# A change to a kernel

A Trainium2 kernel in Tile. Each change is traced through the code before it is run; then its result is given, and at the end why.

## The inputs

From the reference program:

~~~python
D_MODEL = 1024
BATCH = 1
SEQ = 256
DEPTH = 2
PL_DIM = 256
EPS = 1e-6
A_WIDTH = 512
A_GROUPS = 8
CONV_W = 3
SB_HEADS = 8
SB_HEAD_DIM = 64
SB_WIDTH = SB_HEADS * SB_HEAD_DIM
Q_BLOCK = 128
IN_EVEN = 3 * A_WIDTH + 3 * SB_WIDTH
MIX_EVEN = A_WIDTH + SB_WIDTH
C_WIDTH = 2048
C_GROUPS = 8
C_GROUP_DIM = C_WIDTH // C_GROUPS
CHUNK = 128
N_GROUPS = 4
EXP_PER_GROUP = 8
N_EXPERTS = N_GROUPS * EXP_PER_GROUP
TOP_K = 2
D_EXPERT = 256
N_EVEN = (DEPTH + 1) // 2
N_ODD = DEPTH // 2
kernel_name = "hybrid_conv_stickbreak_gmlp_hmoe"
_drawn_inputs = setup_inputs
def setup_inputs(seed: int = 0) -> dict:
    key = jax.random.key(seed)
    ks = jax.random.split(key, 24)
    D = D_MODEL
    return {
        "x": _nrm(ks[0], (BATCH, SEQ, D), 1.0),
        "p": _nrm(ks[1], (DEPTH, BATCH, SEQ, PL_DIM), 1.0),
        "norm_mix": _gain(ks[2], (DEPTH, D)),
        "norm_ffn": _gain(ks[3], (DEPTH, D)),
        "norm_pl": _gain(ks[4], (DEPTH, D)),
        "final_norm": _gain(ks[5], (D,)),
        "w_in_even": _nrm(ks[6], (N_EVEN, D, IN_EVEN), D ** -0.5),
        "conv_w_even": _nrm(ks[7], (N_EVEN, CONV_W, A_WIDTH), CONV_W ** -0.5),
        "w_out_even": _nrm(ks[8], (N_EVEN, MIX_EVEN, D), MIX_EVEN ** -0.5),
        "w_in_odd": _nrm(ks[9], (N_ODD, D, 2 * C_WIDTH), D ** -0.5),
        "g_v_odd": _gain(ks[10], (N_ODD, C_WIDTH)),
        "w_s_odd": _nrm(ks[11], (N_ODD, C_GROUPS, CHUNK, CHUNK), CHUNK ** -0.5),
        "b_s_odd": 1.0 + _nrm(ks[12], (N_ODD, C_GROUPS, CHUNK), 0.02),
        "w_out_odd": _nrm(ks[13], (N_ODD, C_WIDTH, D), C_WIDTH ** -0.5),
        "router_c": _nrm(ks[14], (DEPTH, D, N_GROUPS), D ** -0.5),
        "router_c_b": _nrm(ks[15], (DEPTH, N_GROUPS), 0.01),
        "router_f": _nrm(ks[16], (DEPTH, D, N_EXPERTS), D ** -0.5),
        "router_f_b": _nrm(ks[17], (DEPTH, N_EXPERTS), 0.01),
        "moe_w1": _nrm(ks[18], (DEPTH, N_EXPERTS, D, D_EXPERT), D ** -0.5),
        "moe_w3": _nrm(ks[19], (DEPTH, N_EXPERTS, D, D_EXPERT), D ** -0.5),
        "moe_w2": _nrm(ks[20], (DEPTH, N_EXPERTS, D_EXPERT, D), D_EXPERT ** -0.5),
        "w_pe": _nrm(ks[21], (DEPTH, PL_DIM, D), PL_DIM ** -0.5),
        "w_pg": _nrm(ks[22], (DEPTH, D, D), D ** -0.5),
    }
def setup_inputs(seed=0):
    import zlib
    import numpy as np
    out = dict(_drawn_inputs(seed))
    spreads = {}
    factors = {'norm_pl': 34.405,
     'final_norm': 7.271,
     'g_v_odd': 25.588,
     'b_s_odd': 17.959,
     'router_c_b': 24.66,
     'router_f_b': 3.669}
    for name, (base, spread) in spreads.items():
        noise = np.random.default_rng([zlib.crc32(name.encode()), seed]).standard_normal(out[name].shape)
        drawn = base * np.exp(spread * noise) if base else spread * noise
        out[name] = __import__('jax').numpy.asarray(drawn.astype(out[name].dtype))
    for name, factor in factors.items():
        out[name] = (out[name] * factor).astype(out[name].dtype)
    return out
~~~

## The kernel

This version passes the check below. Parts that the changes do not touch are left out, as marked.

~~~python
from contextlib import ExitStack
import concourse.bass as bass
import concourse.tile as tile
from concourse import mybir
from concourse.bass import ds
F32 = mybir.dt.float32
F32R = mybir.dt.float32r
BF16 = mybir.dt.bfloat16
I32 = mybir.dt.int32
AF = mybir.ActivationFunctionType
ALU = mybir.AluOpType
AX = mybir.AxisListType
P = 128
T = 256
D = 1024
KD = 8
EPS = 1e-6
NG = 4
EPG = 8
NQ = 8
CAP = 32
NE = 32
# ... lines 23 to 32 stand in the diff
AHEAD = 2
OVER_AT = 5
REST_AT = 3
WARM = 28
GAP_WARM = 40
PE_AT = 4
ALIGN = 64
FFN_C, PL_C, MIX_C, NCOL = 28, 44, 60, 68
EVEN_ENG = "aadaad"
def body(tc, x, p, norm_mix, norm_ffn, norm_pl, final_norm,
# ... lines 43 to 49 left out
    cp = ctx.enter_context(tc.tile_pool(name="cp", bufs=1))
    rawp = ctx.enter_context(tc.tile_pool(name="rawp", bufs=BUFS))
    ap_ = ctx.enter_context(tc.tile_pool(name="actp", bufs=2))
    sp_ = ctx.enter_context(tc.tile_pool(name="smallp", bufs=2))
    pp = ctx.enter_context(tc.tile_pool(name="pp", bufs=2, space=bass.MemoryType.PSUM))
    def f(a):
        return a.bitcast(F32)
    def psum(name, tag="mm", dt=F32):
        n = 1024 if tag == "y" else 512
# ... lines 59 to 65 stand in the diff
            views.append(t[:, o:o + w])
# ... lines 67 to 74 stand in the diff
    loads, units = [], []
    pos = {"load": 0, "split": 0, "take": 0, "hold": HOLD[0]}
    raws = {}
    done = {}
    def add_unit(srcs, eng="a", pieces=None, col=None):
        loads.append(srcs)
        width = sum(src.shape[1] * src.shape[2] for src, _ in srcs)
        units.append((width, eng, pieces or max(MIX_PIECES, len(srcs)), col))
    def emit_loads():
        while (pos["load"] < len(loads)
               and len(raws) + 2 * len(done) + 1 + SPARE + pos["hold"] <= BUFS):
            i = pos["load"]
            raw = rawp.tile([P, 2048], F32, name="raw", tag="raw")
            for src, o in loads[i]:
                a, b = src.shape[1], src.shape[2]
                nc.sync.dma_start(raw[:, o:o + a * b].rearrange("p (a b) -> p a b", b=b), src)
            raws[i] = raw
            pos["load"] += 1
    def split_pieces(i, apart=False):
        width, eng, pieces, col = units[i]
        wh = rawp.tile([P, 2048], F32R, name="wh", tag="raw")
        wl = rawp.tile([P, 2048], F32R, name="wl", tag="raw")
        raw = raws.pop(i)
        done[i] = (wh, wl)
        def hi(j):
            c = slice(j * width // pieces, (j + 1) * width // pieces)
            if col is not None:
                nc.scalar.activation(wh[:, c], raw[:, c], AF.Copy, scale=cols[:, col + j:col + j + 1])
            elif eng == "a":
                nc.scalar.copy(wh[:, c], raw[:, c])
            else:
                nc.vector.tensor_copy(wh[:, c], raw[:, c])
        def lo(j):
            c = slice(j * width // pieces, (j + 1) * width // pieces)
            if col is not None:
                nc.vector.scalar_tensor_tensor(wl[:, c], raw[:, c], cols[:, col + j:col + j + 1],
                                               f(wh[:, c]), op0=ALU.mult, op1=ALU.subtract)
            else:
                nc.vector.tensor_tensor(wl[:, c], raw[:, c], f(wh[:, c]), op=ALU.subtract)
# ... lines 114 to 119 left out
    def ahead(n=None, between=None):
        while pos["split"] < min(pos["take"] + (AHEAD if n is None else n), len(units)):
            if units[pos["split"]][1] is None:
                pos["split"] += 1
                continue
            for i, pc in enumerate(split_pieces(pos["split"])):
# ... lines 126 to 129 left out
            pos["split"] += 1
# ... lines 131 to 133 left out
    def take(b, defer=False, keep=False):
        i = pos["take"]
        ahead(1 if defer else AHEAD + 1)
        pos["take"] += 1
# ... lines 138 to 142 left out
    def take_raw(n, b):
        first = pos["take"]
        pos["take"] += n
        pos["split"] = max(pos["split"], pos["take"])
# ... lines 147 to 153 left out
    def col_chunk(w, c0, parts=1, **kw):
        v = w[:, c0:c0 + 256].rearrange("(k p) n -> p k n", p=P)
        n = KD // parts
# ... lines 157 to 167 left out
    def moe_units(li):
# ... lines 169 to 171 left out
        for q in range(NQ):
            four(moe_w1, q, KD)
# ... lines 174 to 177 left out
            four(moe_w3, q, KD)
# ... lines 179 to 212 left out
    h = cp.tile([P, 2, D], F32, name="h")
    grows = act("grows", [8, P])
    rows = act("rows", [NCOL, P])
    nc.sync.dma_start(h[:, 0], x[0, 0:P, :])
    nc.sync.dma_start(grows, norm_mix[0].rearrange("(j c) -> j c", c=P))
    nc.sync.dma_start(h[:, 1], x[0, P:T, :])
    emit_loads()
    ones_b = cp.tile([P, P], BF16, name="ones_b")
    nc.vector.memset(ones_b, 1.0)
    mhalf = cp.tile([P, 2], F32, name="mhalf")
    nc.vector.memset(mhalf, -0.5)
    pone = small("pone", [P, 1])
    nc.vector.memset(pone, 1.0)
    nc.gpsimd.tensor_tensor(pone, pone, mhalf[:, 0:1], op=ALU.pow)
    jp = act("jp", [P, P])
    nc.gpsimd.iota(jp, pattern=[[1, P]], base=0, channel_multiplier=-1,
                   allow_small_or_imprecise_dtypes=True)
    ident = cp.tile([P, P], F32, name="ident")
    nc.vector.tensor_scalar(ident, jp, 0.0, None, op0=ALU.is_equal)
    ident_b = cp.tile([P, P], BF16, name="ident_b")
# ... lines 233 to 246 stand in the diff
    own = cp.tile([P, 2, EPG], F32, name="own")
    nc.gpsimd.iota(own, pattern=[[-4 * CAP, 2], [CAP, EPG]], base=0, channel_multiplier=-1,
                   allow_small_or_imprecise_dtypes=True)
    low = small("low", [P, 2, EPG])
    nc.vector.tensor_scalar(low, own, float(-CAP), None, op0=ALU.is_gt)
    nc.vector.scalar_tensor_tensor(own, own, 0.0, low, op0=ALU.is_le, op1=ALU.mult)
    thr = cp.tile([P, 8, 8], F32, name="thr")
    nc.gpsimd.iota(thr, pattern=[[-1, 8], [1, 8]], base=0, channel_multiplier=0,
                   allow_small_or_imprecise_dtypes=True)
    nc.vector.tensor_scalar(thr, thr, 0.0, -1e-37, op0=ALU.is_lt, op1=ALU.mult)
    for c0, g in ((FFN_C, norm_ffn), (PL_C, norm_pl), (MIX_C, norm_mix[1:2, :])):
        n = 8 * g.shape[0]
        nc.gpsimd.dma_start(rows[c0:c0 + n, :], g.rearrange("l (j c) -> (l j) c", c=P))
    gffn = cp.tile([P, 2, KD], F32, name="gffn")
    nc.gpsimd.dma_start(gffn, norm_ffn.rearrange("l (p k) -> p l k", k=KD))
    cp.tile([P, ALIGN // 4], F32, name="pad")
    nc.gpsimd.dma_start(rows[0:12, :], conv_w_even[0].rearrange("i (j c) -> (i j) c", c=P))
    nc.gpsimd.dma_start(rows[12:28, :], g_v_odd[0].rearrange("(j c) -> j c", c=P))
    gcols = cp.tile([P, 8], F32, name="gcols")
    cols = cp.tile([P, NCOL], F32, name="cols")
    conv_c, gv_c = 0, 12
    def make_cols(dst, src, n, warm=0):
        tpc = psum("tpc", "tp")
        for _ in range(warm):
            nc.tensor.matmul(tpc[:, 128:256], ones_b, ones_b, start=True, stop=True)
        nc.tensor.transpose(tpc[:, 0:n], src, ident[0:n, 0:n])
        nc.vector.tensor_copy(dst, tpc[:, 0:n])
    def router_operands(li):
        wr = cp.tile([P, KD, 36], F32, name=f"wr{li}", tag="wr")
        nc.gpsimd.dma_start(wr[:, :, 0:NG], router_c[li].rearrange("(k p) n -> p k n", p=P))
        nc.gpsimd.dma_start(wr[:, :, NG:36], router_f[li].rearrange("(k p) n -> p k n", p=P))
        br = cp.tile([P, 36], F32, name=f"br{li}", tag="br", bufs=2)
# ... lines 279 to 281 left out
    class Norm:
        def __init__(self):
            self.ss = small("ss", [P, 2, 2])
            self.r = None
        def square(self, tt, n):
            c = slice(n * 512, (n + 1) * 512)
            junk = act("junk", [P, 512], BF16)
            nc.scalar.activation(junk, h[:, tt, c], AF.Square, scale=1.0 / 32.0,
                                 accum_out=self.ss[:, tt, n:n + 1])
        def rstd(self, tts=(0, 1)):
            if self.r is None:
                self.r = small("rstd", [P, 2])
            s = slice(tts[0], tts[-1] + 1)
            rstd_of(self.r[:, s], self.ss[:, s, 0], self.ss[:, s, 1])
            return self.r
        def rows(self):
            ps = psum("rb", "tp")
            for tt in range(2):
                nc.tensor.transpose(ps[:, tt * P:(tt + 1) * P],
                                    self.r[:, tt:tt + 1].to_broadcast([P, P]), ident)
            rb = act("rbc", [P, T])
            nc.vector.tensor_copy(rb, ps[:, 0:T])
            return rb
    def rstd_of(r, a, b):
        e = small("msq", [P, 2])[:, 0:a.shape[1]]
        nc.vector.scalar_tensor_tensor(e, a, EPS, b, op0=ALU.add, op1=ALU.add)
        nc.gpsimd.tensor_tensor(r, e, mhalf[:, 0:a.shape[1]], op=ALU.pow)
    def turned(tt, n):
        tp = psum("tp", "tp")
        for j in range(4):
            k = 4 * n + j
            nc.tensor.transpose(tp[:, j * P:(j + 1) * P], h[:, tt, k * P:(k + 1) * P], ident)
        return tp.rearrange("p (k t) -> p k t", t=P)
    def turn(tt, n, hi, lo, col=None):
        tv = turned(tt, n)
        dh = hi[:, 4 * n:4 * n + 4, tt * P:(tt + 1) * P]
        if col is not None:
            xt = big("xt", [P, 4, P])
            g = cols[:, col + 4 * n:col + 4 * n + 4].unsqueeze(2).to_broadcast([P, 4, P])
# ... lines 321 to 327 left out
    def proj_cols(xH, xL, first=False):
# ... lines 329 to 331 left out
        for c in range(2):
            s = slice(c * P, (c + 1) * P)
            o = ps[:, c * T:(c + 1) * T]
            seqs.append([[(o, w[:, k, s], xx[:, k, :]) for k in range(KD)]
                         for w, xx in ((wh, xH), (wh, xL), (wl, xH))])
        if first:
            seq = [m for i in range(3) for k in range(KD) for m in (seqs[0][i][k], seqs[1][i][k])]
        else:
            seq = [m for c in range(2) for i in range(3) for m in seqs[c][i]]
        for i, (o, w, xx) in enumerate(seq):
            st = i == 0 or (not first and i == 3 * KD)
            nc.tensor.matmul(o, w, xx, start=st, stop=True if first else i % (3 * KD) == 3 * KD - 1,
                             skip_group_check=first)
        return ps.rearrange("p (c t) -> p c t", t=T)
    def proj_rows(xH, xL, tag="mm", hook=None, mid=None):
        pss = [psum("pr", tag)[:, 0:512] for _ in range(2)]
# ... lines 348 to 356 left out
    def rows_part(ps, xH, xL, wh, wl, i, tt, c, between=None):
# ... lines 358 to 360 left out
    def out_acc(ps, ys, first, last, after=None, more=0):
        ahead(1 if last else AHEAD + 1 + more)
        wh, wl = take(D, True)
        for n in range(2):
            c = slice(n * 512, (n + 1) * 512)
            for tt in range(2):
                s = slice(tt * P, (tt + 1) * P)
                mm3(ps[tt][:, c], [(yH[:, s], yL[:, s]) for yH, yL in ys],
# ... lines 369 to 371 left out
    def add_h(ps, tt, n):
        c = slice(n * 512, (n + 1) * 512)
        nc.vector.tensor_tensor(h[:, tt, c], h[:, tt, c], ps, op=ALU.add)
# ... lines 375 to 377 left out
    def permuted(xc, tt):
        nc.scalar.copy(xc[:, tt], h[:, tt, :].rearrange("t (p k) -> t k p", k=KD))
    def finish_mixer(li, ops, ys, nxt, wr):
        pos["hold"] = MOE_HOLD[0]
        g = cols[:, FFN_C + 8 * li:FFN_C + 8 * li + 8].unsqueeze(2).to_broadcast([P, KD, 36])
        nc.vector.tensor_tensor(wr, wr, g, op=ALU.mult)
        hT = big("hT", [P, KD, T])
        lps = psum("lps", "mm")
        def logits(tt, n):
            for k in range(4 * n, 4 * n + 4):
                nc.tensor.matmul(lps[:, tt * 64:tt * 64 + 36], hT[:, k, tt * P:(tt + 1) * P],
                                 wr[:, k, :], start=(tt == 0 and k == 0), stop=True,
                                 skip_group_check=True)
        def after(tt, n):
            add_h(ops[tt][:, n * 512:(n + 1) * 512], tt, n)
            if n == 0 or tt == 0:
                nxt.square(tt, n)
            if (tt, n) == (0, 1):
                turn_plain(0, 0, hT)
# ... lines 397 to 402 stand in the diff
        nxt.rstd()
        logits(0, 0)
        turn_plain(1, 1, hT)
        xc = big("xc", [P, 2, KD, P])
        for tt in range(2):
            permuted(xc, tt)
        logits(1, 0)
# ... lines 410 to 412 left out
        for _ in range(GAP_WARM):
            nc.tensor.matmul(wps[:, 0:P], ones_b, ones_b, start=True, stop=True)
        return lps, xc
    def bt(a):
        return a.unsqueeze(1).to_broadcast([P, 2, T])
    def even_mixer(norm, late_loads):
        xH = big("xTH", [P, KD, T], F32R)
        xL = big("xTL", [P, KD, T], F32R)
        nc.scalar.activation(small("warm", [P, 1]), mhalf[:, 0:1], AF.Square)
        make_cols(gcols, grows, 8, WARM)
        xps = [psum("xps", t)[:, 0:512].rearrange("p (k a t) -> p k a t", a=2, t=P)
               for t in ("y", "y", "tp", "tp")]
        for tt in range(2):
            for k in range(KD):
                nc.tensor.transpose(xps[k // 2][:, k % 2, tt, :], h[:, tt, k * P:(k + 1) * P],
                                    ident)
        first = split_pieces(0, apart=True)
        pos["split"] = 1
        def view(a):
            return a.rearrange("p (a t) -> p a t", t=P)
        for n in range(2):
            norm.square(0, n)
        for k in range(KD):
# ... lines 436 to 453 stand in the diff
        make_cols(cols, rows, NCOL)
        rb = norm.rows()
        nc.vector.scalar_tensor_tensor(qk[:, 0, 0:2, :], ps, 0.125, bt(rb), op0=ALU.mult,
                                       op1=ALU.mult)
        ps = proj_cols(xH, xL)
        nc.vector.scalar_tensor_tensor(qk[:, 0, 2:4, :], ps, 0.125, bt(rb), op0=ALU.mult,
                                       op1=ALU.mult)
        rb2 = act("rbc", [P, T])
        nc.vector.tensor_tensor(rb2, rb, rb, op=ALU.mult)
        for i in range(2):
            ps = proj_cols(xH, xL)
# ... lines 465 to 476 stand in the diff
            for i, rr in enumerate(rows):
                nc.tensor.matmul(z[:, i, 0:256], qk[rr, 1, hp, 0:P], qk[rr, 0, hp, :], start=True,
                                 stop=True)
            for i, rr in enumerate(rows):
                nc.tensor.matmul(z[:, i, 256:384], qk[rr, 1, hp, P:T], qk[rr, 0, hp, P:T],
                                 start=False, stop=True, skip_group_check=True)
            for i in range(2):
                for c in (0, 256):
                    nc.tensor.matmul(z[:, i, c:c + P], ident_b, negmask, start=False, stop=True,
                                     skip_group_check=True)
            zs[hp] = z
        def att_soft(hps):
            att = big("att", [P, 2, 2, 384])
            for i, hp in enumerate(hps):
                sps[hp] = att[:, i]
                nc.scalar.activation(sps[hp], zs[hp][:, :, 0:384], AF.Abs)
            ahead(3)
            for hp in hps:
                nc.scalar.activation(sps[hp], sps[hp], AF.Exp, scale=-1.0)
            for hp in hps:
                nc.scalar.activation(sps[hp], sps[hp], AF.Ln, bias=1.0)
# ... lines 498 to 504 stand in the diff
                nc.vector.tensor_tensor(xs[hp][1], sps[hp], f(xs[hp][0]), op=ALU.subtract)
        def att_sum(hp):
            z = zs[hp]
            for i in range(2):
                for x in xs[hp]:
                    nc.tensor.matmul(z[:, i, 0:384], negtri, x[:, i], start=False, stop=True,
                                     skip_group_check=True)
                for x in xs[hp]:
                    nc.tensor.matmul(z[:, i, 128:256], negones, x[:, i, 256:384], start=False,
                                     stop=True, skip_group_check=True)
            nc.scalar.activation(sps[hp], z[:, :, 0:384], AF.Exp)
        def att_av(hp):
            aT = sps[hp]
            yb = psum("yb", "tp")[:, 0:T]
            for tt, c in ((0, slice(0, T)), (1, slice(P, T))):
                for i in range(2):
                    vs = slice(hp * P + i * 64, hp * P + (i + 1) * 64)
                    nc.tensor.matmul(yb[i * 64:(i + 1) * 64, c], v[:, tt, vs],
                                     aT[:, i, c.start + 128 * tt:c.stop + 128 * tt],
# ... lines 524 to 543 stand in the diff
            nc.vector.tensor_tensor(acc, bps, acc, op=ALU.mult)
            nc.scalar.copy(yH[:, 2 * i:2 * i + 2, :], acc)
            nc.vector.tensor_tensor(yL[:, 2 * i:2 * i + 2, :], acc, f(yH[:, 2 * i:2 * i + 2, :]),
                                    op=ALU.subtract)
        for i in range(2):
# ... lines 549 to 562 stand in the diff
            conv_out(bps, acc, i)
        pos["hold"] = HOLD[1]
        ops = [psum("ops", "y") for _ in range(2)]
        nxt = Norm()
        for i, kt in enumerate(EVEN_ORDER):
            ys = [(yH[:, kt + j, :], yL[:, kt + j, :]) for j in range(2)]
            if i < 3:
                out_acc(ops, ys, i == 0, False, more=i == 2)
            if i == 3:
                lps, xc = finish_mixer(0, ops, ys, nxt, late["r"][0])
# ... lines 573 to 578 stand in the diff
            pss = proj_rows(xH, xL, ("mm", "y")[b % 2], hook=hook if b == 0 else None)
            if b == 0:
                r = norm.rstd()
            if b == 1:
                rb = norm.rows()
            if b == 2:
                make_w_sT()
            for tt in range(2):
                nc.scalar.activation(v[tt][:, b, :], pss[tt], AF.Gelu_apprx_tanh,
                                     scale=r[:, tt:tt + 1])
                sq = act("junk", [P, 512], BF16)
# ... lines 590 to 598 stand in the diff
        ss = small("ssv", [P, 2, 2])
        nc.vector.tensor_tensor(ss, ssp[:, :, 0:2], ssp[:, :, 2:4], op=ALU.add)
        rv = small("rv", [P, 2])
        rstd_of(rv, ss[:, :, 0], ss[:, :, 1])
        wms = big("wms", [P, 2, 8, P])
        for c in range(2):
            nc.vector.tensor_scalar(wms[:, c], w_sT, rv[:, c:c + 1], None, op0=ALU.mult)
        def gate(i, u):
            u, gt = u
            gps = psum("gps", "tp").rearrange("p (j t) -> p j t", t=T)
            for j in range(2):
                dt = 2 * i + j
                for c in range(2):
                    vs = slice((dt % 4) * P, (dt % 4) * P + P)
                    nc.tensor.matmul(gps[:, j, c * P:(c + 1) * P], v[c][:, dt // 4, vs],
                                     wms[:, c, i, :], start=True, stop=True)
            for j in range(2):
                dt = 2 * i + j
                bb = b_bc[:, i, :].unsqueeze(1).to_broadcast([P, 2, P])
                nc.vector.scalar_tensor_tensor(
                    gt[:, j, :].rearrange("p (c t) -> p c t", t=P),
# ... lines 620 to 633 stand in the diff
        for i in range(8):
            ys_next = gate(i + 1, u) if i < 7 else None
            if i < 7:
                out_acc(ops, ys, i == 0, False, more=i == 6)
# ... lines 638 to 646 stand in the diff
    def turn_p(ptok):
        pHL = big("pHL", [P, 2, 2, T], F32R)
        pH, pL = pHL[:, 0], pHL[:, 1]
        for tt in range(2):
            tp = psum("tp", "tp")
            for k in range(2):
                nc.tensor.transpose(tp[:, k * P:(k + 1) * P], ptok[:, tt, k::2], ident)
            tv = tp[:, 0:256].rearrange("p (k t) -> p k t", t=P)
# ... lines 655 to 662 left out
        ps = psum("peps", "tp")
        mm3(ps, [(pH[:, j, s], pL[:, j, s]) for j in range(2)],
            [(wh[:, j, n * 512:(n + 1) * 512], wl[:, j, n * 512:(n + 1) * 512])
             for j in range(2)], True, True)
        nc.scalar.copy(pe[:, tt, n * 512:(n + 1) * 512], ps)
    def moe(li, norm, lps, xc, br):
        r = norm.r
        lg = small("lg", [P, 2, 36])
# ... lines 671 to 677 stand in the diff
                                    op=ALU.is_gt)
            rk = small(tagp + "r", [P, 2, n])
            nc.vector.tensor_reduce(rk, d, axis=AX.X, op=ALU.add)
            return rk
        def by_expert(a, b):
            return (a.unsqueeze(2).to_broadcast([P, 2, NG, EPG]),
                    b.unsqueeze(3).to_broadcast([P, 2, NG, EPG]))
        rps = psum("rps", "mm")
        for tt in range(2):
            nc.vector.scalar_tensor_tensor(lg[:, tt], lps[:, tt * 64:tt * 64 + 36], r[:, tt:tt + 1],
                                           br, op0=ALU.mult, op1=ALU.add)
        lc = lg[:, :, 0:NG]
        G = small("G", [P, 2, NG])
        nc.vector.tensor_scalar(G, rank_in(lc, NG, "c"), 0.5, None, op0=ALU.is_lt)
        pr = small("pr", [P, 2, NG, EPG])
        nc.vector.tensor_tensor(pr, lg[:, :, NG:36].rearrange("p a (g e) -> p a g e", e=EPG),
                                G.unsqueeze(3).to_broadcast([P, 2, NG, EPG]), op=ALU.mult)
        lsel = small("lsel", [P, 2, EPG])
        nc.vector.tensor_reduce(lsel, pr.rearrange("p a g e -> p a e g"), axis=AX.X, op=ALU.add)
        rk = rank_in(lsel, EPG, "f")
        Mb = small("Mb", [P, 2, NG, EPG], BF16)
        for tt in range(2):
# ... lines 700 to 703 left out
        for tt in range(2):
            o = rps[:, NE * tt:NE * tt + NE]
            for a in range(tt + 1):
                nc.tensor.matmul(o, ones_b if a < tt else upper_b, Mf[:, a, :],
                                 start=(tt == 0), stop=True, skip_group_check=True)
        for a in range(2):
            nc.tensor.matmul(rps[:, 64:64 + NE], ones_b, Mf[:, a, :], start=False,
                             stop=True, skip_group_check=True)
        rank = rps[:, 0:64].rearrange("p (a e) -> p a e", a=2)
        place = small("place", [P, 2, NE])
        nc.vector.scalar_tensor_tensor(place, Mf, -1000.0, rank, op0=ALU.mult, op1=ALU.add)
        S, xg = {}, {}
        def select(g):
            S[g] = act("S", [P, 2, EPG, CAP])
            for tt in range(2):
                nc.vector.tensor_tensor(
                    S[g][:, tt], place[:, tt, g * EPG:(g + 1) * EPG].unsqueeze(2).to_broadcast(
                        [P, EPG, CAP]),
                    slots.unsqueeze(1).to_broadcast([P, EPG, CAP]), op=ALU.is_equal)
            S[g] = S[g].rearrange("p a e s -> p a (e s)")
        def gather(g, k0, n, tag, c0=0, c1=256):
            if k0 == 0 and c0 == 0:
# ... lines 726 to 735 stand in the diff
        select(0)
        gather(0, 0, 4, "y", 0, P)
        gather(0, 4, 4, "y", 0, P)
        mc, m1 = small("mc", [P, 2]), small("m1", [P, 2])
        nc.vector.tensor_reduce(mc, lc, axis=AX.X, op=ALU.max)
        nc.vector.tensor_reduce(m1, lsel, axis=AX.X, op=ALU.max)
        ec = small("ec", [P, 2, NG])
        nc.vector.tensor_tensor(ec, lc, bc(mc, NG), op=ALU.subtract)
# ... lines 744 to 746 left out
        nc.scalar.activation(small("warm", [P, 1]), mhalf[:, 0:1], AF.Silu)
        nc.vector.scalar_tensor_tensor(lsel, rk, 1.5, lsel, op0=ALU.is_lt, op1=ALU.mult)
        zf = small("zf", [P, 2])
        nc.vector.tensor_reduce(zf, lsel, axis=AX.X, op=ALU.add)
        zc = small("zcs", [P, 2])
        nc.vector.tensor_reduce(zc, ec, axis=AX.X, op=ALU.add)
        nc.vector.tensor_tensor(zf, zf, zc, op=ALU.mult)
        rz = small("rz", [P, 2])
# ... lines 755 to 757 left out
        comb = cp.tile([P, 2, NG, EPG + 1], F32, name="comb", tag="comb")
        nc.vector.tensor_tensor(comb[:, :, :, 0:EPG], *by_expert(lsel, G), op=ALU.mult)
        nc.vector.tensor_copy(comb[:, :, :, EPG], bc(r, NG))
        over = cp.tile([P, 2, NE], F32, name="over", tag="over")
        for tt in range(2):
            nc.vector.scalar_tensor_tensor(
                over[:, tt].rearrange("p (g e) -> p g e", e=EPG),
                rank[:, tt].rearrange("p (g e) -> p g e", e=EPG), float(CAP),
                comb[:, tt, :, 0:EPG], op0=ALU.is_ge, op1=ALU.mult)
        cmi = small("cmi", [P, NE + 1], I32)
        nc.vector.tensor_copy(cmi[:, 0:NE], rps[:, 64:64 + NE])
        cmax = small("cmax", [P, 1])
        nc.vector.tensor_reduce(cmax, rps[:, 64:64 + NE], axis=AX.X, op=ALU.max)
        nc.vector.tensor_copy(cmi[:, NE:NE + 1], cmax)
        def up(w, q, ws, by):
# ... lines 773 to 775 left out
            for e0 in range(0, 4, by):
                for k in range(KD):
                    for e in range(e0, e0 + by):
                        c = (q % 2) * P + e * CAP
                        nc.tensor.matmul(ps[e * CAP:(e + 1) * CAP, :], x[:, k, c:c + CAP],
                                         ts[e][:, k, :], start=(k == 0), stop=(k == KD - 1))
                drop_raw(first + e0, by)
            return ps
        def places(q):
            c = slice((q % 2) * P, (q % 2 + 1) * P)
            s = S[q // 2]
# ... lines 787 to 790 left out
            for tt in range(2):
                nc.tensor.transpose(ps[:, 128 + tt * P:128 + (tt + 1) * P], s[:, tt, c], ident)
            gt = small("gts", [P, 2])
            nc.vector.tensor_copy(gt[:, 1:2], ps[:, EPG:EPG + 1])
            nc.vector.scalar_tensor_tensor(small("gjunk", [P, EPG]), ps[:, 0:EPG], 1.0,
                                           own[:, q % 2, :], op0=ALU.mult, op1=ALU.mult,
                                           accum_out=gt[:, 0:1])
            st = act("ST", [P, T], F32R)
            nc.scalar.copy(st, ps[:, 128:128 + T])
            return gt, st
        def silu(ps, gt):
            sl = act("sl", [P, DE])
            nc.scalar.activation(sl, ps, AF.Silu, scale=gt[:, 1:2])
            return sl
        def hidden(sl, ps):
            he = act("he", [P, DE])
            nc.vector.tensor_tensor(he, sl, ps, op=ALU.mult)
            return he
        def turn_hidden(he, gs=None):
            tp = psum("htp", "tp")
            for j in range(2):
                nc.tensor.transpose(tp[:, j * P:(j + 1) * P], he[:, j::2], ident)
# ... lines 813 to 816 left out
        def down(gs, after=None):
# ... lines 818 to 832 left out
        def weigh(ps, gt, n, o):
            c = slice(n * 512, (n + 1) * 512)
            nc.scalar.activation(o[:, 0, c], ps[:, c], AF.Copy, scale=gt[:, 0:1])
            nc.vector.scalar_tensor_tensor(o[:, 1, c], ps[:, c], gt[:, 0:1], f(o[:, 0, c]), op0=ALU.mult,
# ... lines 837 to 844 left out
        def overflow():
            cnt = nc.values_load(cmi[0:1, NE:NE + 1], min_val=0, max_val=T)
            with tc.If(cnt > CAP):
                xT = big("xov", [P, KD, T])
                tmp = big("tov", [P, 8, DE])
                for k in range(KD):
                    ps = psum("xop", "tp")[:, 0:T]
                    for tt in range(2):
                        nc.tensor.transpose(ps[:, tt * P:(tt + 1) * P], xc[:, tt, k, :], ident)
                    nc.scalar.activation(xT[:, k, :], ps, AF.Copy,
                                         scale=gffn[:, li, k:k + 1])
                with tc.For_i(0, NE, 1) as ei:
                    def whole(w, k):
                        t = rawp.tile([P, 2048], F32, name="wo", tag="raw")
# ... lines 859 to 862 left out
                    w1, w3, w2 = whole(moe_w1, KD), whole(moe_w3, KD), whole(moe_w2, 2)
                    for tt in range(2):
                        hp = psum("hps", "mm")
                        for i, wt in enumerate((w1, w3)):
                            for k in range(KD):
                                nc.tensor.matmul(hp[:, i * DE:(i + 1) * DE],
                                                 xT[:, k, tt * P:(tt + 1) * P], wt[:, k, :],
                                                 start=(k == 0), stop=(k == KD - 1))
                        sl, he = tmp[:, 4 * tt], tmp[:, 4 * tt + 1]
                        nc.scalar.activation(sl, hp[:, 0:DE], AF.Silu, scale=r[:, tt:tt + 1])
                        nc.vector.scalar_tensor_tensor(he, sl, over[:, tt, ds(ei, 1)],
                                                       hp[:, DE:2 * DE], op0=ALU.mult,
                                                       op1=ALU.mult)
                        gT = turn_hidden(he, tmp[:, 4 * tt + 2].rearrange("p (j t) -> p j t", j=2))
# ... lines 877 to 887 left out
        def down_out(q, gs, pl):
            ps = down(gs)
            o = big("o", [P, 2, D], F32R)
# ... lines 891 to 894 left out
        pos["hold"] = MOE_HOLD[4]
        pl, gs = {}, None
        for q in range(NQ):
            p1 = up(1, q, take_raw(4, DE), 4)
            if q == PE_AT - 1:
                pos["hold"] = MOE_HOLD[1]
# ... lines 901 to 903 left out
            if q > 0:
                gs = turn_hidden(he)
                down_out(q - 1, gs, pl.pop(q - 1))
            if q == PE_AT:
                pe = big("pe", [P, 2, D])
# ... lines 909 to 914 left out
            he = hidden(sl, p3)
# ... lines 916 to 920 left out
            if q % 2 == 1 and q // 2 < NG - 1:
                select(q // 2 + 1)
                for k0 in range(0, KD, 2):
                    gather(q // 2 + 1, k0, 2, "tp")
            if q == OVER_AT:
                pos["hold"] = MOE_HOLD[2]
            if q == OVER_AT + 1:
                overflow()
                pos["hold"] = MOE_HOLD[3]
                emit_loads()
        pos["hold"] = HOLD[2]
        gs = turn_hidden(he)
        oF = big("oF", [P, D])
        gt, st = pl.pop(NQ - 1)
# ... lines 935 to 937 left out
        def after(ps, n):
            c = slice(n * 512, (n + 1) * 512)
            nc.scalar.activation(oF[:, c], ps[:, c], AF.Copy, scale=gt[:, 0:1])
            if n == 0:
                first.extend(split_pieces(pos["split"], apart=True))
                pos["split"] += 1
# ... lines 944 to 953 left out
        xH = big("xTH", [P, KD, T], F32R)
        xL = big("xTL", [P, KD, T], F32R)
        pss = [sums(0, 0), sums(1, 0)]
        add_h(pss[0], 0, 0)
        nxt.square(0, 0)
# ... lines 959 to 962 left out
        nxt.square(1, 0)
# ... lines 964 to 967 left out
        def rest():
            pss.append(sums(1, 1))
            for tt in range(2):
                add_h(pss[2 + tt], tt, 1)
                nxt.square(tt, 1)
            nxt.rstd()
        return pe, nxt, xH, xL, rest
    def per_layer(norm, pe, xH, xL, rest, turn_next=None):
        nxt = Norm()
        if turn_next is None:
            hg = big("hg", [P, 2, D])
            g = big("grow", [P, D])
# ... lines 980 to 987 left out
        def sigmoid(ps, tt, gt):
            nc.scalar.activation(gt, ps, AF.Sigmoid, scale=r[:, tt:tt + 1])
            return gt
        def gated(gt, tt, c):
            nc.vector.tensor_tensor(gt, gt, pe[:, tt, c], op=ALU.mult)
            nc.vector.tensor_tensor(h[:, tt, c], h[:, tt, c], gt, op=ALU.add)
        def quarters(pss, n, piece=None):
            gts = carve("gts", 512, 512)
# ... lines 996 to 999 left out
            for tt in range(2):
# ... lines 1001 to 1004 left out
                nxt.square(tt, n)
# ... lines 1006 to 1008 left out
        r = norm.r
        nc.scalar.activation(small("warm", [P, 1]), mhalf[:, 0:1], AF.Sigmoid)
        if turn_next is not None:
            quarters(pss, 0)
            pss = proj_rows(xH, xL, "y", hook=hook1)
            (piece,) = split_pieces(pos["split"], apart=True)
            pos["split"] += 1
# ... lines 1016 to 1020 left out
        sq = small("ss3", [P, 3])
        rr = small("rfin", [P, 2])
        cs = [(0, 0, 512), (1, 0, 256), (1, 256, 512)]
        pss = []
        for j, (tt, c0, c1) in enumerate(cs):
# ... lines 1026 to 1028 left out
        gts = carve("gts", 512, 256, 256)
# ... lines 1030 to 1041 left out
        for j, (tt, c0, c1) in enumerate(cs):
# ... lines 1043 to 1047 left out
            junk = act("junk", [P, 512], BF16)
            nc.scalar.activation(junk[:, 0:c1 - c0], h[:, tt, o], AF.Square, scale=1.0 / 32.0,
                                 accum_out=sq[:, j:j + 1])
            nc.vector.tensor_tensor(hg[:, tt, o], h[:, tt, o], g[:, o], op=ALU.mult)
            if j == 1:
                sigmoid(pss[2], 1, gts[2])
                rstd_of(rr[:, 0:1], nxt.ss[:, 0, 0:1], sq[:, 0:1])
                nc.vector.tensor_tensor(sq[:, 1:2], sq[:, 1:2], nxt.ss[:, 1, 0:1], op=ALU.add)
# ... lines 1056 to 1060 left out
    def load_p(li):
        t = big("ptok", [P, 2, 256])
# ... lines 1063 to 1067 left out
    norm, lps, xc = even_mixer(Norm(), late_loads)
    pe, norm, pxH, pxL, rest = moe(0, norm, lps, xc, late["r"][1])
    xT = {}
    def turn_next(tt, n):
        if not xT:
            xT["h"] = big("xTH1", [P, KD, T], F32R)
            xT["l"] = big("xTL1", [P, KD, T], F32R)
        turn(tt, n, xT["h"], xT["l"], MIX_C)()
    norm = per_layer(norm, pe, pxH, pxL, rest, turn_next)
    wsb = big("wsb", [P, 2, 8, P])
    w_sT, b_bc = wsb[:, 0], wsb[:, 1]
    w_raw = big("w_raw", [P, 8, P])
    nc.gpsimd.dma_start(w_raw, w_s_odd[0].rearrange("g t s -> t g s"))
    nc.gpsimd.dma_start(b_bc.rearrange("p g t -> p (g t)"),
# ... lines 1082 to 1087 stand in the diff
                nc.tensor.transpose(tp[:, k * P:(k + 1) * P], w_raw[:, g0 + k, :], ident)
            nc.vector.tensor_tensor(w_sT[:, g0:g0 + 4, :], tp.rearrange("p (k t) -> p k t", t=P),
                                    causal.unsqueeze(1).to_broadcast([P, 4, P]), op=ALU.mult)
    def hook():
        for t in range(2):
            turn_next(t, 1)
    norm, lps, xc = odd_mixer(norm, xT["h"], xT["l"], w_sT, b_bc, make_w_sT, wr, hook)
    pe, norm, pxH, pxL, rest = moe(1, norm, lps, xc, br)
    per_layer(norm, pe, pxH, pxL, rest)
# ... lines 1097 to 1100 left out
def kernel(**inputs):
# ... lines 1102 to 1107 left out
    for name in _INS:
        a = np.ascontiguousarray(inputs[name])
        arrays[f"in_{name}_dram"] = a
        args.append(nc.dram_tensor(f"in_{name}_dram", a.shape, mybir.dt.from_np(a.dtype),
                                   kind="ExternalInput").ap())
    args.append(nc.dram_tensor("out_0_dram", (1, T, D), F32, kind="ExternalOutput").ap())
# ... lines 1114 to 1117 left out
~~~

## The check

Each version is built for the chip and then run in the instruction-level simulator with its race detector on. The run must end, and the outputs must be finite and agree with the reference within bounds. A version can fail by a data race, a semaphore race, a deadlock, NaN or inf, wrong values, a read of memory that it has not written, or a refusal by the build. The simulator fills memory that was never written with NaN and refuses most reads of bytes that still belong to an earlier tile. Tile gives a tile its slot at its first write; tiles of one tag take their slots in the order in which the code first writes them, while other ready work may be reordered; a deadlock over slots is found when the kernel is built.

## Change 1, to the kernel above

~~~diff
--- before.py
+++ after.py
@@ -23,10 +23,10 @@
 DE = 256
 HEADS = 8
 NEG = -1.0e30
-BUFS = 24
-SPARE = 4
-HOLD = (10, 2, 9, 9, 6)
-MOE_HOLD = (-2, 3, 8, 4, -1)
+BUFS = 25
+SPARE = 1
+HOLD = (9, 2, 10, 8, 8, 6, 8)
+MOE_HOLD = (1, 6, 11, 7, 2, 1)
 UP_PIECES = 2
 DOWN_PIECES = 2
 MIX_PIECES = 1
@@ -59,7 +59,9 @@
         return pp.tile([P, n], dt, name=name, tag=tag)
     def big(name, shape, dt=F32):
         return rawp.tile(shape, dt, name=name, tag="raw")
-    act_tag = {"rbc": "ST", "rows": "ST", "grows": "ST", "jp": "S"}
+    act_tag = {"rbc": "ST", "rows": "ST", "grows": "ST", "causal": "ST", "jp": "S",
+               "junk": "he", "fd": "he", "cd": "he"}
+    twice = ("ST",)
     def carve(name, *widths):
         t, o, views = big(name, [P, 2048]), 0, []
         for w in widths:
@@ -67,8 +69,8 @@
             o += w
         return views
     def act(name, shape, dt=F32):
-        return ap_.tile(shape, dt, name=name, tag=act_tag.get(name, name),
-                        bufs=1 if name == "junk" else 2)
+        tag = act_tag.get(name, name)
+        return ap_.tile(shape, dt, name=name, tag=tag, bufs=2 if tag in twice else 1)
     pairs = ("gts", "ss", "rstd", "msq")
     def small(name, shape, dt=F32):
         return sp_.tile(shape, dt, name=name, tag=name, bufs=2 if name in pairs else 1)
@@ -233,14 +235,8 @@
     nc.vector.tensor_copy(ident_b, ident)
     negmask = cp.tile([P, P], BF16, name="negmask")
     nc.vector.tensor_scalar(negmask, jp, 0.0, NEG, op0=ALU.is_le, op1=ALU.mult)
-    negtri = cp.tile([P, P], F32R, name="negtri")
-    nc.vector.tensor_scalar(negtri, jp, 0.0, -1.0, op0=ALU.is_le, op1=ALU.mult)
-    negones = cp.tile([P, P], F32R, name="negones")
-    nc.vector.tensor_scalar(negones, jp, 0.0, -1.0, op0=ALU.mult, op1=ALU.add)
     upper_b = cp.tile([P, P], BF16, name="upper_b")
     nc.vector.tensor_scalar(upper_b, jp, 0.0, None, op0=ALU.is_gt)
-    causal = cp.tile([P, P], F32, name="causal")
-    nc.vector.tensor_scalar(causal, jp, 0.0, None, op0=ALU.is_ge)
     slots = cp.tile([P, CAP], F32, name="slots")
     nc.gpsimd.iota(slots, pattern=[[1, CAP]], base=-1000, channel_multiplier=0,
                    allow_small_or_imprecise_dtypes=True)
@@ -397,6 +393,7 @@
                 turn_plain(1, 0, hT)
         out_acc(ops, ys, False, True, after)
         done.clear()
+        pos["hold"] = MOE_HOLD[5]
         emit_loads()
         turn_plain(0, 1, hT)
         nxt.square(1, 1)
@@ -436,18 +433,19 @@
             nc.scalar.activation(view(xH[:, k, :]), xps[k // 2][:, k % 2], AF.Copy,
                                  scale=gcols[:, k:k + 1])
         first[0][0]()
+        for n in range(2):
+            norm.square(1, n)
         for k in range(KD):
             if k == 3:
                 first[1][0]()
             nc.vector.scalar_tensor_tensor(view(xL[:, k, :]), xps[k // 2][:, k % 2],
                                            gcols[:, k:k + 1], view(f(xH[:, k, :])),
                                            op0=ALU.mult, op1=ALU.subtract)
+            if k == KD - 2:
+                r = norm.rstd()
         first[0][1]()
         first[1][1]()
         emit_loads()
-        for n in range(2):
-            norm.square(1, n)
-        r = norm.rstd()
         late_loads()
         qk = big("qk", [P, 2, 4, T])
         ps = proj_cols(xH, xL, first=True)
@@ -465,12 +463,17 @@
             nc.vector.tensor_tensor(qk[:, 1, 2 * i:2 * i + 2, :], ps, bt(rb), op=ALU.mult)
         vps = proj_rows(xH, xL)
         ahead()
-        v = big("v", [P, 2, 512])
+        vc = big("vc", [P, 4, 512])
+        v, zc, hs = vc[:, 0:2], *[vc[:, j].rearrange("p (c t) -> p c t", c=2) for j in (2, 3)]
         for tt in range(2):
             nc.scalar.activation(v[:, tt], vps[tt], AF.Copy, scale=r[:, tt:tt + 1])
         yH = big("yH", [P, 8, T], F32R)
         yL = big("yL", [P, 8, T], F32R)
         zs, sps, xs = {}, {}, {}
+        sx = [rawp.tile([P, 2048], F32R, name="spx", tag="raw") for _ in range(2)]
+        negtri, negones = sx[0][:, 1536:1664], sx[0][:, 1664:1792]
+        nc.vector.tensor_scalar(negtri, upper_b, -1.0, None, op0=ALU.add)
+        nc.vector.tensor_scalar(negones, upper_b, 0.0, -1.0, op0=ALU.mult, op1=ALU.add)
         def att_z(hp):
             z = pp.tile([P, 2, 512], F32, name="z", tag="y")
             rows = [slice(i * 64, (i + 1) * 64) for i in range(2)]
@@ -498,7 +501,7 @@
             for hp in hps:
                 nc.vector.scalar_tensor_tensor(sps[hp], zs[hp][:, :, 0:384], 0.0, sps[hp],
                                                op0=ALU.max, op1=ALU.add)
-                x = rawp.tile([P, 2048], F32R, name="spx", tag="raw")
+                x = sx[hp % 2]
                 xs[hp] = [x[:, j * 768:j * 768 + 768].rearrange("p (i t) -> p i t", i=2)
                           for j in range(2)]
                 nc.scalar.copy(xs[hp][0], sps[hp])
@@ -524,20 +527,18 @@
                                      start=(tt == 0), stop=True, skip_group_check=tt == 1)
             nc.scalar.copy(yH[:, 4 + hp, :], yb)
             nc.vector.tensor_tensor(yL[:, 4 + hp, :], yb, f(yH[:, 4 + hp, :]), op=ALU.subtract)
-        def halves(a):
-            return a.rearrange("p (c t) -> p c t", c=2)
-        def conv(gps, hs, zc, acc, i):
-            nc.vector.memset(zc[:, :, 0:2], 0.0)
-            nc.vector.tensor_tensor(zc[:, :, 2:T + 2], gps, hs, op=ALU.mult)
+        def conv(gps, i):
+            nc.vector.tensor_tensor(zc, gps, hs, op=ALU.mult)
+            acc = hs
             for c in range(2):
-                j = 2 * i + c
-                nc.vector.tensor_scalar(acc[:, c], zc[:, c, 0:T], cols[:, conv_c + j:conv_c + j + 1], None,
+                j = conv_c + 2 * i + c
+                nc.vector.tensor_scalar(acc[:, c], zc[:, c], cols[:, j + 8:j + 9], None,
                                         op0=ALU.mult)
-                for w in (1, 2):
-                    nc.vector.scalar_tensor_tensor(acc[:, c], zc[:, c, w:T + w],
-                                                   cols[:, conv_c + 4 * w + j:conv_c + 4 * w + j + 1],
-                                                   acc[:, c],
-                                                   op0=ALU.mult, op1=ALU.add)
+                for w in (1, 0):
+                    o = 2 - w
+                    nc.vector.scalar_tensor_tensor(acc[:, c, o:T], zc[:, c, 0:T - o],
+                                                   cols[:, j + 4 * w:j + 4 * w + 1],
+                                                   acc[:, c, o:T], op0=ALU.mult, op1=ALU.add)
             nc.vector.tensor_tensor(acc, acc, bt(rb), op=ALU.mult)
             return acc
         def conv_out(bps, acc, i):
@@ -549,14 +550,15 @@
             pair = (2 * i, 2 * i + 1)
             for hp in pair:
                 att_z(hp)
+            if i == 1:
+                pos["hold"] = HOLD[4]
             att_soft(pair)
             hps = proj_cols(xH, xL)
-            hs, zc, acc = [halves(a) for a in carve("conv", 2 * T, 2 * T + 4, 2 * T)]
             nc.vector.tensor_tensor(hs, hps, bt(rb2), op=ALU.mult)
             gps = proj_cols(xH, xL)
             for hp in pair:
                 att_sum(hp)
-            acc = conv(gps, hs, zc, acc, i)
+            acc = conv(gps, i)
             bps = proj_cols(xH, xL)
             for hp in pair:
                 att_av(hp)
@@ -573,6 +575,7 @@
         return nxt, lps, xc
     def odd_mixer(norm, xH, xL, w_sT, b_bc, make_w_sT, wr, hook):
         rb = None
+        pos["hold"] = HOLD[6]
         v = [big("v0", [P, 4, 512]), big("v1", [P, 4, 512])]
         ssp = small("ssp", [P, 2, 4])
         for b in range(4):
@@ -590,9 +593,11 @@
                 nc.vector.scalar_tensor_tensor(sq, v[tt][:, b, :], 1.0 / 2048, v[tt][:, b, :],
                                                op0=ALU.mult, op1=ALU.mult,
                                                accum_out=ssp[:, tt, b:b + 1])
-        def proj_u():
+        ug = big("ug", [P, 2, 2, 2, T])
+        yb = big("yb", [P, 2, 2, 2, T], F32R)
+        def proj_u(n):
             ups = proj_cols(xH, xL)
-            u, gt = [a.rearrange("p (c t) -> p c t", c=2) for a in carve("u", 2 * T, 2 * T)]
+            u, gt = ug[:, n % 2, 0], ug[:, n % 2, 1]
             nc.vector.tensor_tensor(u, ups, bt(rb), op=ALU.mult)
             nc.scalar.activation(u, u, AF.Gelu_apprx_tanh)
             return u, gt
@@ -620,14 +625,13 @@
                     gps[:, j, :].rearrange("p (c t) -> p c t", t=P),
                     cols[:, gv_c + dt:gv_c + 1 + dt], bb, op0=ALU.mult, op1=ALU.add)
             nc.vector.tensor_tensor(gt, gt, u, op=ALU.mult)
-            yHL = big("yHL", [P, 2, 2, T], F32R)
-            yH, yL = yHL[:, 0], yHL[:, 1]
+            yH, yL = yb[:, i % 2, 0], yb[:, i % 2, 1]
             nc.scalar.copy(yH, gt)
             nc.vector.tensor_tensor(yL, gt, f(yH), op=ALU.subtract)
             return [(yH[:, j, :], yL[:, j, :]) for j in range(2)]
-        u = proj_u()
+        u = proj_u(0)
         ys = gate(0, u)
-        u = proj_u()
+        u = proj_u(1)
         ops = [psum("ops", "y") for _ in range(2)]
         pos["hold"] = HOLD[3]
         nxt = Norm()
@@ -638,9 +642,9 @@
             else:
                 lps, xc = finish_mixer(1, ops, ys, nxt, wr)
             if i < 6:
-                u = proj_u()
+                u = proj_u(i + 2)
             if i == 5:
-                pos["hold"] = HOLD[4]
+                pos["hold"] = HOLD[5]
                 emit_loads()
             ys = ys_next
         return nxt, lps, xc
@@ -671,7 +675,7 @@
         def bc(a, n):
             return a.unsqueeze(2).to_broadcast([P, 2, n])
         def rank_in(vals, n, tagp):
-            d = small(tagp + "d", [P, 2, n, n])
+            d = act(tagp + "d", [P, 2, n, n])
             nc.vector.tensor_tensor(d, vals.unsqueeze(2).to_broadcast([P, 2, n, n]),
                                     vals.unsqueeze(3).to_broadcast([P, 2, n, n]), op=ALU.subtract)
             nc.vector.tensor_tensor(d, d, thr[:, 0:n, 0:n].unsqueeze(1).to_broadcast([P, 2, n, n]),
@@ -726,10 +730,11 @@
                 xg[g] = big("xg", [P, KD, 256])
             m = c1 - c0
             ps = psum("gat", tag)[:, 0:n * m].rearrange("p (k t) -> p k t", t=m)
-            for k in range(n):
-                for tt in range(2):
+            for tt in range(2):
+                for k in range(n):
                     nc.tensor.matmul(ps[:, k], xc[:, tt, k0 + k, :], S[g][:, tt, c0:c1],
-                                     start=(tt == 0), stop=(tt == 1))
+                                     start=(tt == 0 and k * m % 512 == 0), stop=True,
+                                     skip_group_check=True)
             nc.vector.tensor_tensor(xg[g][:, k0:k0 + n, c0:c1], ps,
                                     gffn[:, li, k0:k0 + n].unsqueeze(2).to_broadcast([P, n, m]),
                                     op=ALU.mult)
@@ -1082,6 +1087,8 @@
                         b_s_odd.rearrange("o g t -> o (g t)").to_broadcast([P, 1024]))
     wr, br = router_operands(1)
     def make_w_sT():
+        causal = act("causal", [P, P])
+        nc.vector.tensor_tensor(causal, upper_b, ident, op=ALU.add)
         for g0 in (0, 4):
             tp = psum("wtp", "tp")
             for k in range(4):
~~~

### Trace

1. Hunks in order, no judgement.
 - Constants: `BUFS` 24 to 25, `SPARE` 4 to 1, new `HOLD` (7 entries) and `MOE_HOLD` (6): the slots of tag "raw".
 - `act_tag`, `twice`, `act`: `causal` joins "ST"; `junk`, `fd`, `cd` join "he"; only "ST" keeps two slots.
 - Constants `negtri`, `negones`, `causal` leave pool cp.
 - `finish_mixer`: a hold set before `emit_loads()`.
 - `even_mixer`: `square(1, n)` and `rstd` move earlier; `vc` holds `v`, `zc`, `hs`; `sx` holds both spx tiles and negtri/negones; `conv` is rewritten; `HOLD[4]` at i == 1.
 - `odd_mixer`: `HOLD[6]`; `ug` and `yb` replace per-call tiles; `HOLD[5]`.
 - `rank_in`: `d` moves to the act pool.
 - `gather`: loop order and start flags.
 - `make_w_sT`: builds `causal`.

2. Space. act: ST 2048, S 2048, sl 1024, he 1024, gHL 1024 = 7168, against 13312 before. Printed cp tiles, padded to 32 bytes: about 12672, including h at 8192. Printed small tiles: about 2.1 KB. Total near 226.7 KB, or about 2.7 KB below 224 KiB (229376). Change: +8192 - 6144 - 1536 (three constants) - 640 (fd, cd) = -128 bytes. The old sum, near 226.8 KB, already exceeds the 208 KiB that the Trainium skill's SBUF page calls usable after the descriptor scratch, so this build reserves less. The exact ceiling is not printed; no overrun is shown.

3. Tag "he", one slot. Does another tile on it need the slot while `he` is live? `he = hidden(sl, p3)` at q is read by `turn_hidden(he)` at q + 1, or after the loop for q = 7. Between them come `select`, `gather` and `overflow()`, and the printed part of overflow uses `tmp[:, 4 * tt + 1]`, not `act`. `cd` and `fd` are each reduced inside `rank_in` before q = 0. `junk` is written in mixers, after the last `turn_hidden`, and in per_layer. At q, `turn_hidden(he)` for q - 1 stands above the new `hidden`. Largest size: junk 512 x 2 = 1024 bytes, he 256 x 4 = 1024, fd 512. Closed.

4. Tag "S", one slot. Is S[0] still needed when `select(1)` writes at q = 1? `silu(ps, gt)` needs the `gt` of `places(q)`, so places(1) precedes `he = hidden(sl, p3)`, which precedes the select. `up(1, 1, ...)` reads `c = (q % 2) * P`, so the second half of gather 0 is also earlier. For q = 3 and 5 the gathers follow the select directly. `jp` is last read by `upper_b`, long before S[0]. `sl` is read by `hidden(q)` before `silu(q+1)`. Closed.

5. Tag "ST", two slots. Startup: grows, rows; then rb after `make_cols(gcols...)`, then rb2 after `make_cols(cols...)`. Odd layer: rb at b == 1, causal at b == 2 while rb lives. The st tiles of moe(0) are finished by then. Two live tiles, two slots. Values: jp = column - partition; `upper_b` is 1 for jp > 0 and `ident` is 1 for jp == 0, so the sum is jp >= 0, as before.

6. negtri: `upper_b + -1` gives 0 for jp > 0 and -1 for jp <= 0, equal to the old. negones: upper * 0 - 1 = -1. Both are VectorE outputs in F32R, SBUF to SBUF. They sit in sx[0] columns 1536..1791; xs use 0..1535 (j x 768 + 768). No overlap. Pair (0,1) uses sx[0], sx[1]; pair (2,3) rewrites them after att_sum(0) and att_sum(1) in the code, and Tile orders a write after those reads. Both xs halves are written before the sums.

7. vc: [P,4,512] F32 is one 8 KiB slot; `zc`, `hs` are views [P,2,256]. Old tap w read z[t - 2 + w]. New: w = 2 writes all of acc with `cols[:, j + 8]`, j including conv_c + 2i + c. w = 1: o = 1, acc[1:256] += z[0:255] x cols[j + 4]. w = 0: o = 2, acc[2:256] += z[0:254] x cols[j]. All three match, with zero padding implied. Does acc = hs destroy an input? zc is formed first, and hs is not read again. hs for i = 1 is written after `conv_out(bps, acc, 0)`. One PSUM input (gps) per instruction. Equal.

8. square(1, n) earlier: h[:, 1] is loaded at the start, ss entries (1,0), (1,1) are written before `rstd` at k = 6. `r` is first used at the v evacuation. Correct.

9. gather. For "y", n = 4, m = 128: 512 fp32, one bank; start only at tt = 0, k = 0. For "tp", n = 2, m = 256: again start at k = 0 only. By the Trainium skill's PSUM page a `first_mm` clears the bits of the whole bank over the written quadrants, so k = 1.. at tt = 0 overwrite and tt = 1 adds. Output covers all 128 partitions and the columns are disjoint. A two-bank tile would get a second start at k*m = 512. Equal sums.

10. ug and yb: proj_u(0), gate(0), proj_u(1); at i = 0 gate(1) writes yb[1] while out_acc(0) reads yb[0]; proj_u(2) then overwrites ug[0], done with gate 0. Middle, i = 3: gate(4) writes yb[0], last read by out_acc(2), already issued. Last: gate(7) at i = 6 uses ug[1] from proj_u(7) at i = 5; finish_mixer reads yb[1]. Each is 2*2*2*256*4 = 8 KiB. Correct.

11. Raw slots: can a first write wait for a release that only comes later? Load ceiling N = len(raws) + 2 len(done) after a load is BUFS - SPARE - hold: old 20 - hold, new 24 - hold. Moe phases: old 22, 17, 12, 16, 21 for entries 0 to 4; new 23, 18, 13, 17, 22, each one up with one more slot. At `MOE_HOLD[5]` = 1: 23 raws, hT and xc make 25; the old 22 + 2 made 24.

12. Even mixer, ceiling 15 at hold 9. Others at the first `att_av`: xH, xL, qk, vc, yH, yL, sx x 2, att = 9, and perhaps ptok, 10. 15 + 10 = 25 if done still counts the unit whose matmuls are past, and less in fact, because that unit's two slots are free by then. Where `take` drops a unit from done is left out; `done.clear()` after the last out_acc suggests that the current unit stays counted. At i == 1 the ceiling is 16 with the same others, and one taken unit's two slots are again free. With HOLD[1] = 2 the ceiling is 22; others yH, yL; unit 15's split adds two slots after unit 12's two are freed: 24. Under the other reading of `take` it would be 26.

13. Odd mixer: HOLD[6] = 8 gives 16, with xH, xL, v0, v1, wsb, w_raw, then wms, ug, yb after w_raw is done: at most 8 others, 24. HOLD[3] = 8: 16 + 8 (v0, v1, wsb, wms, xH, xL, ug, yb) = 24. HOLD[5] = 6: 18 + 6 after xH, xL end. HOLD[2] = 10 gives 14 at the end of moe, where the lines of `sums` are left out. No cycle is shown.

14. Arithmetic, tags and PSUM flags all close. The remaining risks are slots tight to 25 and a space ceiling not printed; neither yields a printed failure. The riskiest new access is negtri inside sx[0] beside the rewritten xs, closed by `x[:, j * 768:j * 768 + 768]`, which ends at 1536. The forecast is a pass, with a slot deadlock as the main alternative.

Verdict before the run: it passes the check (chance of passing: 77 in 100).

### Result

The version passed the check. It also gave the right result on a Trainium2 chip.

## Why change 1 passed

A near version deadlocked:

~~~text
DeadlockException: Deadlock detected!
Tile xg_1305 (needed by I-1315, InstTensorTensor from kernel.py::737) is waiting for a slot of tag 'raw' of pool 'rawp' (bufs=24); all of that tag's slots are held by raw_1037, raw_1039, raw_1041, raw_1043, raw_1045, raw_1047, raw_1049, raw_1079, raw_1105, raw_1107, raw_1136, raw_1184, raw_1186, raw_1188, raw_1190, raw_1192, raw_511, raw_637, raw_718, raw_823, raw_825, raw_881, raw_962, xc_1216.
If the tiles on a line above must be live at the same time, raise bufs= for their tag or give some of them another tag.
  line 1118, in kernel: with tile.TileContext(nc) as tc:
~~~

From that version to this one (the hunks that bear on the fault; 8 others are left out):

~~~diff
--- before.py
+++ after.py
@@ -24,8 +24,8 @@
 HEADS = 8
 NEG = -1.0e30
-BUFS = 24
+BUFS = 25
 SPARE = 1
 HOLD = (9, 2, 10, 8, 8, 6, 8)
-MOE_HOLD = (3, 6, 11, 7, 2, 0)
+MOE_HOLD = (1, 6, 11, 7, 2, 1)
 UP_PIECES = 2
 DOWN_PIECES = 2
~~~

The place nearest to breaking is the stretch from `finish_mixer` into the first `gather`. `emit_loads` counts only `raws` and `done`, not `hT`, `xc` or `xg`. After `done.clear()`, its condition lets `raws` reach BUFS - SPARE - hold.

The near version had 24 - 1 - 0 = 23, leaving one slot. Its message lists exactly 23 raw tiles and `xc_1216`. `xg` therefore has no slot. The raw tiles are weights: `up` reads `xg` in its matmuls and only afterwards calls `drop_raw`, so none of the weights it consumes is released before `xg` exists. Likely `hT` held the last slot first, and `xc` took it after the logits; the message does not show that.

This version has 25 - 1 - 1 = 23 with two slots over. `hT` and `xc` fit together, and when `logits(1, 0)` and the other reads of `hT` end, `xg` takes its slot: 23 + `xc` + `xg` = 25. Thus the last entry of `MOE_HOLD`, 1 in place of 0, is what keeps it right: the slots left over are SPARE + hold, here 2 in place of 1, whatever `BUFS` is, because the load ceiling rises with `BUFS`; `BUFS = 25` keeps that ceiling at 23. The cuts in the act pool and the constants help pay for the added 8192 bytes.

The deciding rule is the printed load condition together with the message: tiles live at once must fit the tag's slots.

The trace in hindsight. Step 11 decided it: "23 raws, hT and xc make 25" is a right count, but it stops before `xg`, which is where the near version stuck; `xg` fits only by taking the slot of `hT`.

Step 8 is false in "`r` is first used at the v evacuation": `norm.rows()` reads the same tile as `self.r` earlier, for `rb`. It still comes after `rstd`, so the finding stands.

Step 12 rested on left-out lines of `take`, and step 13 left `sums` open. The pass settles that no slot deadlock occurs there, and that the space in step 2 fits this build. It does not show which reading of `take` is true.

To carry over. When a change retunes slot counts and prefetch holds, count at each hold the prefetched tiles plus every uncounted tile that must be live before the first of them is released, through to the first consumer's own operand (here `xc` and `xg`).
